# A change to a kernel

A Trainium2 kernel in Tile. Each change is traced through the code before it is run; then its result is given, and at the end why.

## The reference

~~~python
import math
import jax, jax.numpy as jnp
from jax import lax
import numpy as np
D_MODEL = 1024
BATCH = 1
SEQ = 2048
DEPTH = 1
MIX_WIDTH = D_MODEL
SB_WIDTH = D_MODEL // 2
SB_HEADS = 8
SB_HEAD_DIM = SB_WIDTH // SB_HEADS
POOL_WIDTH = MIX_WIDTH - SB_WIDTH
POOL_WINDOWS = (2, 4, 8, 16)
POOL_GROUPS = len(POOL_WINDOWS)
POOL_GROUP_DIM = POOL_WIDTH // POOL_GROUPS
IN_WIDTH = 3 * SB_WIDTH + POOL_WIDTH
D_FF = -(-8 * D_MODEL // (3 * 256)) * 256
Q_BLOCK = 128
N_MOD = 6
EPS = 1e-6
kernel_name = "hybrid_stickbreak_pool_block"
def rmsnorm(x, g):
    xf = x.astype(jnp.float32)
    y = xf * lax.rsqrt(jnp.mean(xf * xf, axis=-1, keepdims=True) + EPS)
    return (y * g.astype(jnp.float32)).astype(x.dtype)
def stick_breaking_attention(q, k, v):
    S = q.shape[2]
    inv_sqrt = 1.0 / math.sqrt(q.shape[-1])
    outs = []
    for i in range(S // Q_BLOCK):
        L = (i + 1) * Q_BLOCK
        qb = q[:, :, i * Q_BLOCK:L].astype(jnp.float32)
        kb = k[:, :, :L].astype(jnp.float32)
        vb = v[:, :, :L].astype(jnp.float32)
        z = jnp.einsum('bhqd,bhkd->bhqk', qb, kb) * inv_sqrt
        t_idx = i * Q_BLOCK + jnp.arange(Q_BLOCK)[:, None]
        s_idx = jnp.arange(L)[None, :]
        mask = s_idx < t_idx
        log1m = jnp.where(mask, -jax.nn.softplus(z), 0.0)
        after = lax.cumsum(log1m, axis=3, reverse=True) - log1m
        logw = jax.nn.log_sigmoid(z) + after
        w = jnp.where(mask, jnp.exp(jnp.where(mask, logw, 0.0)), 0.0)
        outs.append(jnp.einsum('bhqk,bhkd->bhqd', w, vb))
    return jnp.concatenate(outs, axis=2).astype(v.dtype)
def pooling_mixer(u, w_pool, pool_scale):
    B, S, P = u.shape
    uf = u.astype(jnp.float32)
    cs = jnp.concatenate([jnp.zeros((B, 1, P), jnp.float32), jnp.cumsum(uf, axis=1)], axis=1)
    t = jnp.arange(S)
    parts = []
    for g, win in enumerate(POOL_WINDOWS):
        sl = slice(g * POOL_GROUP_DIM, (g + 1) * POOL_GROUP_DIM)
        lo = jnp.maximum(t + 1 - win, 0)
        cnt = (t + 1 - lo).astype(jnp.float32)
        csg = cs[..., sl]
        mean = (csg[:, 1:] - csg[:, lo]) / cnt[None, :, None]
        parts.append(mean - uf[..., sl])
    pooled = jnp.stack(parts, axis=2)
    y = jnp.einsum('bsgc,gcd->bsgd', pooled, w_pool.astype(jnp.float32)).reshape(B, S, P)
    return (y * pool_scale.astype(jnp.float32)).astype(u.dtype)
def setup_inputs(seed: int = 0) -> dict:
    key = jax.random.key(seed)
    ks = jax.random.split(key, 16)
    f32 = jnp.float32
    def nrm(k, shape, fan_in):
        return jax.random.normal(k, shape, f32) * fan_in ** -0.5
    def gain(k):
        return 1.0 + 0.05 * jax.random.normal(k, (DEPTH, D_MODEL), f32)
    return {
        "x": jax.random.normal(ks[0], (BATCH, SEQ, D_MODEL), f32),
        "c": jax.random.normal(ks[1], (BATCH, D_MODEL), f32),
        "w_cond": nrm(ks[2], (DEPTH, D_MODEL, N_MOD * D_MODEL), D_MODEL),
        "b_cond": 0.01 * jax.random.normal(ks[3], (DEPTH, N_MOD * D_MODEL), f32),
        "g_mix_pre": gain(ks[4]),
        "g_mix_post": gain(ks[5]),
        "w_in": nrm(ks[6], (DEPTH, D_MODEL, IN_WIDTH), D_MODEL),
        "w_pool": nrm(ks[7], (DEPTH, POOL_GROUPS, POOL_GROUP_DIM, POOL_GROUP_DIM), POOL_GROUP_DIM),
        "pool_scale": 1.0 + 0.1 * jax.random.normal(ks[8], (DEPTH, POOL_WIDTH), f32),
        "w_out": nrm(ks[9], (DEPTH, MIX_WIDTH, D_MODEL), MIX_WIDTH),
        "g_ffn_pre": gain(ks[10]),
        "g_ffn_post": gain(ks[11]),
        "w_gate": nrm(ks[12], (DEPTH, D_MODEL, D_FF), D_MODEL),
        "w_up": nrm(ks[13], (DEPTH, D_MODEL, D_FF), D_MODEL),
        "w_down": nrm(ks[14], (DEPTH, D_FF, D_MODEL), D_FF),
    }
def reference(x, c, w_cond, b_cond, g_mix_pre, g_mix_post, w_in, w_pool, pool_scale,
              w_out, g_ffn_pre, g_ffn_post, w_gate, w_up, w_down):
    B, S, D = x.shape
    for l in range(DEPTH):
        mod = jax.nn.silu(c) @ w_cond[l] + b_cond[l]
        shift_m, scale_m, gate_m, shift_f, scale_f, gate_f = [
            m[:, None, :] for m in jnp.split(mod, N_MOD, axis=-1)]
        h = rmsnorm(x, g_mix_pre[l]) * (1.0 + scale_m) + shift_m
        proj = h @ w_in[l]
        q, k, v, u = jnp.split(proj, [SB_WIDTH, 2 * SB_WIDTH, 3 * SB_WIDTH], axis=-1)
        to_heads = lambda a: a.reshape(B, S, SB_HEADS, SB_HEAD_DIM).transpose(0, 2, 1, 3)
        attn = stick_breaking_attention(to_heads(q), to_heads(k), to_heads(v))
        attn = attn.transpose(0, 2, 1, 3).reshape(B, S, SB_WIDTH)
        pool = pooling_mixer(u, w_pool[l], pool_scale[l])
        mix = jnp.concatenate([attn, pool], axis=-1) @ w_out[l]
        x = x + gate_m * rmsnorm(mix, g_mix_post[l])
        h = rmsnorm(x, g_ffn_pre[l]) * (1.0 + scale_f) + shift_f
        f = (jax.nn.silu(h @ w_gate[l]) * (h @ w_up[l])) @ w_down[l]
        x = x + gate_f * rmsnorm(f, g_ffn_post[l])
    return x
_drawn_inputs = setup_inputs
def setup_inputs(seed=0):
    import zlib
    import numpy as np
    out = dict(_drawn_inputs(seed))
    spreads = {}
    factors = {'b_cond': 3.724}
    for name, (base, spread) in spreads.items():
        noise = np.random.default_rng([zlib.crc32(name.encode()), seed]).standard_normal(out[name].shape)
        drawn = base * np.exp(spread * noise) if base else spread * noise
        out[name] = __import__('jax').numpy.asarray(drawn.astype(out[name].dtype))
    for name, factor in factors.items():
        out[name] = (out[name] * factor).astype(out[name].dtype)
    return out
~~~

## The kernel

This version passes the check below. Parts that the changes do not touch are left out, as marked.

~~~python
import itertools
from contextlib import ExitStack
import concourse.bass as bass
import concourse.tile as tile
from concourse import mybir
from concourse.masks import make_identity
from concourse._compat import with_exitstack
F32 = mybir.dt.float32
F32R = mybir.dt.float32r
AF = mybir.ActivationFunctionType
ALU = mybir.AluOpType
ET = mybir.EngineType
PSUM = bass.MemoryType.PSUM
DRAM = bass.MemoryType.DRAM
P = 128
S = 2048
D = 1024
KC = D // P
HK = KC // 2
# ... lines 20 to 23 left out
DFF = 2816
NF = DFF // P
TB = 512
NTB = S // TB
NT = S // P
EPS = 1e-6
LAG = 2
OFF = 7
PRB = 6
# ... lines 33 to 38 stand in the diff
@with_exitstack
def block_kernel(ctx, tc, x, c, w_cond, b_cond, g_mix_pre, g_mix_post, w_in, w_pool,
                 pool_scale, w_out, g_ffn_pre, g_ffn_post, w_gate, w_up, w_down, out):
    nc = tc.nc
    xf = x[0]
# ... lines 44 to 47 left out
    def raw(ap):
        return ap.bitcast(F32)
    def split(hi, lo, src, low=nc.vector):
        nc.scalar.copy(hi, src)
        low.tensor_tensor(lo, src, raw(hi), ALU.subtract)
    def rows(w):
        return w.rearrange("(kc p) n -> p kc n", p=P)
    def mm3(ps, terms, first=True, last=True):
        n = len(terms)
        for i, ((lh, ll), (rh, rl)) in enumerate(terms):
            nc.tensor.matmul(ps, lh, rh, start=first and i == 0, stop=False)
            nc.tensor.matmul(ps, lh, rl, start=False, stop=False)
            nc.tensor.matmul(ps, ll, rh, start=False, stop=last and i == n - 1)
    def open_pool(stack, name, bufs=1, side=None):
# ... lines 62 to 65 left out
    def dt(name, shape):
        return dram.tile(shape, F32, tag=name, name=name)
    qd = [[dt(f"qd{i}_{tb}", [2, P, TB]) for tb in range(NTB)] for i in range(4)]
    kd = [[dt(f"kd{i}_{tb}", [2, P, TB]) for tb in range(NTB)] for i in range(4)]
    vd = [dt(f"vd{i}", [TB, HEADS, P]) for i in range(NTB)]
    mtd = [dt(f"mtd{i}", [KC, P, TB]) for i in range(NTB)]
    mld = [dt(f"mld{i}", [HK, P, TB]) for i in range(NTB)]
    x1d = [dt(f"x1d{i}", [P, D]) for i in range(NT)]
# ... lines 74 to 82 stand in the diff
    gfd = dt("gfd", [P, D])
    ident = const.tile([P, P], F32, tag="ident", name="ident")
    make_identity(nc, ident)
    mhalf = const.tile([P, 1], F32, tag="mhalf", name="mhalf")
    nc.vector.memset(mhalf, -0.5)
# ... lines 88 to 91 left out
        for tag, bufs, words in tags:
# ... lines 93 to 96 left out
    def ft(tag, name, shape=(P, TB)):
        return fx.tile(list(shape), F32, tag=tag, bufs=FT[tag], name=name)
    def rstd_of(pool, ss, name):
        v = pool.tile([P, 1], F32, tag="rs_v", bufs=2, name=f"{name}_v")
        nc.vector.tensor_scalar(v, ss, 1.0 / D, EPS, ALU.mult, ALU.add)
# ... lines 102 to 104 left out
    def modulated_t(pool, new_ps, xs, a, b, name):
        for half in range(2):
# ... lines 107 to 110 left out
            h32 = ft("tr", f"{name}_h{half}", (P, 4, P)) if pool is fx else pool.tile([P, 4, P], F32, tag="h32", bufs=8 if pool is op else 4, name=f"{name}_h{half}")
            for j in range(4):
# ... lines 113 to 116 left out
                else:
                    nc.vector.tensor_scalar(h32[:, j, :], pt[:, j * P:(j + 1) * P],
                                            a[:, kc:kc + 1], b[:, kc:kc + 1], ALU.mult, ALU.add)
            yield slice(4 * half, 4 * half + 4), h32
    ph1 = ExitStack()
    order = ExitStack()
    order.enter_context(tc.manual_schedule(engines={ET.PE, ET.Activation, ET.DVE, ET.Pool}))
# ... lines 124 to 129 left out
    turn = [0]
# ... lines 131 to 176 left out
        ps = t_ps(f"cp{part}")
# ... lines 178 to 183 left out
    def gate_part(acc, part, g_post, dst):
# ... lines 185 to 188 left out
        for _ in range(5):
            yield
        for half in range(2):
            cols = slice(half * TB, (half + 1) * TB)
# ... lines 193 to 206 left out
    def cond_sums(part, acc):
        for kc in range(KC):
# ... lines 209 to 212 left out
            else:
                nc.scalar.mul(wc, wc, cs[:, kc:kc + 1])
                other = wc if kc == 6 else other
# ... lines 216 to 227 left out
        for _ in range(1 if part in (2, 5) else 6):
# ... lines 229 to 245 left out
        for _ in end:
            yield
    def normed_rows(tb, j, xs=None):
# ... lines 249 to 266 left out
    def tokens(tb, k, cols=slice(0, TB)):
# ... lines 268 to 275 left out
    def put_tokens(tb, j, xs):
        hi, lo = ht[tb]
        cols = slice(j * P, (j + 1) * P)
# ... lines 279 to 298 left out
        pool, tag, bufs = (tokp, "e", 2) if tb < 2 else (wst, "e", 1)
# ... lines 300 to 308 left out
    def pool_ops(tb, ps, g):
# ... lines 310 to 314 left out
        def take():
            if m is None:
                nc.scalar.copy(u[:, 16:], ps)
            else:
                nc.scalar.mul(u[:, 16:], ps, 1.0 / win)
                nc.scalar.copy(m, ps)
            if tb == 2:
                nc.scalar.mul(u[:, 0:16], halo[g], 1.0 / win)
            else:
                nc.gpsimd.tensor_copy(u[:, 0:16], halo[g])
            nc.gpsimd.tensor_copy(halo[g], u[:, TB:TB + 16])
        yield take
        prev, step, ahead, n = u, 1, 1, 0
        while step < win:
# ... lines 329 to 331 left out
            prev, step, ahead, n = cur, 2 * step, ahead + 2 * step, n + 1
        if m is None:
            m = up.tile([P, TB], F32, tag="um", bufs=2, name=f"um{g}_{tb}")
        def mean():
# ... lines 336 to 340 left out
            if tb == 0:
                first = up.tile([P, 16], F32, tag="uf", name=f"uf{g}")
# ... lines 343 to 368 left out
        kind, m = chunk
# ... lines 370 to 386 left out
    def pieces(th, chunks, tasks, loaded):
        loaded = dict(enumerate(loaded))
        todo = {}
        for n in {n: 0 for n, _ in tasks if n not in loaded}:
            at = KC * [n for n, _ in tasks].index(n)
# ... lines 392 to 394 left out
        for at in sorted(at for at in todo if at < 0):
            for n, part in todo[at]:
                loaded[n] = chunk_load(chunks[n], th)
        for i, (n, tb) in enumerate(tasks):
            kind, m = chunks[n]
            ps = mm_ps(f"{kind}{m}_{tb}", attending)
            for k in range(KC):
# ... lines 402 to 405 left out
                mm3(ps, [((w[1][:, k, :], w[2][:, k, :]), tokens(tb, k))],
                    first=k == 0, last=k == KC - 1)
# ... lines 408 to 421 left out
    def take_chunk(chunk, tb, ps):
        kind, m = chunk
        if kind == "u":
            ops = pool_ops(tb, ps, m)
# ... lines 426 to 429 left out
    def v_pieces(wvs, pool):
        for tb in (1, 0, 2, 3):
            for j in range(4):
# ... lines 433 to 435 left out
                cols = slice(j * P, (j + 1) * P)
                for k in range(KC):
                    mm3(ps, [(tokens(tb, k, cols), (wvs[0][:, k, :], wvs[1][:, k, :]))],
                        first=k == 0, last=k == KC - 1)
# ... lines 440 to 453 left out
        for n, _ in enumerate(main):
# ... lines 455 to 458 left out
        for ops, _, _ in sides:
# ... lines 460 to 469 left out
    loaded = []
# ... lines 471 to 501 left out
        for half in range(2):
# ... lines 503 to 511 left out
    def columns(ps, src, first=0, by=None, start=None):
        by = ones[0:src.shape[0], 0:1] if by is None else by
# ... lines 514 to 516 left out
    def sums_end(half, ps):
        ks = slice(4 * half, 4 * half + 4)
        both, rest = (t.rearrange("p (m k) -> p m k", m=2)[:, :, ks] for t in (sumsq, colv[:, 0:2 * KC]))
# ... lines 520 to 524 left out
    def modulate(tb, kc, src, lows=()):
# ... lines 526 to 528 left out
        nc.scalar.activation(hi, src, AF.Identity, bias=b, scale=a)
# ... lines 530 to 549 left out
        if (n, tb) not in first_ps:
            first_ps[n, tb] = first_banks.get((n, tb), z_ps)(f"first{n}_{tb}")
        ps = first_ps[n, tb]
# ... lines 553 to 561 left out
    sums = z_ps("am")
# ... lines 563 to 571 left out
    loaded.append(chunk_load(chunks[2], 0, [tokp.tile([P, KC, P], F32R, tag="xs", name=f"third{n}") for n in "hl"], new_acc(1).rearrange("p (k n) -> p k n", k=KC)))
# ... lines 573 to 642 left out
    loaded.append(chunk_load(chunks[3], 0, [tokp.tile([P, KC, P], F32R, tag="xt", name=f"fourth{n}") for n in "hl"]))
# ... lines 644 to 666 left out
    rest = rest_of_cond()
# ... lines 668 to 682 left out
    def v_weight_ops():
        for _ in rest:
# ... lines 685 to 689 left out
        for j in range(4):
            cols = slice(j * P, (j + 1) * P)
# ... lines 692 to 714 left out
    def out_weight_ops():
# ... lines 716 to 718 left out
        def load(i):
            k, half = jobs[i]
            nc.sync.dma_start(w32[:, i % KC], w_out[k * P:(k + 1) * P, half * TB:(half + 1) * TB])
# ... lines 722 to 727 left out
        for _ in range(6):
# ... lines 729 to 788 left out
        h, tb, sc = u
# ... lines 790 to 819 left out
        h, tb, sc = u
# ... lines 821 to 830 left out
    def values_step(u, b, wh, wl, lo0):
        h, tb, sc = u
        hp, j = h // 2, h % 2
        first = sc == tb and b == 0
        last = sc == 0 and b == 3
# ... lines 836 to 848 left out
        h, tb, sc = u
# ... lines 850 to 872 left out
    for _ in range(START // 2):
# ... lines 874 to 888 left out
    def banks(*order):
        return bank_cycle(*(BANKS[i] for i in order))
    f_ps = banks(*range(8))
    low_ps = None
    def mix_load(T):
        tb, cols = T // 4, slice((T % 4) * P, (T % 4 + 1) * P)
# ... lines 895 to 917 left out
        for half in range(2):
# ... lines 919 to 921 left out
    def mix_products(T, mh, ml):
        pss = []
        for nh in range(2):
            cs2 = slice(nh * TB, (nh + 1) * TB)
            pss.append(f_ps(f"mix{T}_{nh}"))
            for k in range(KC):
                mm3(pss[nh], [((mh[:, k, :], ml[:, k, :]), (wo[k][0][:, cs2], wo[k][1][:, cs2]))],
                    first=k == 0, last=k == KC - 1)
# ... lines 930 to 944 left out
    for n in range(len(steps) + OFF):
        late_values = len(waiting) > LAG and waiting[0][0][1] == waiting[0][0][2] and waiting[0][1] == 0
        if len(waiting) > LAG and not late_values:
            values_step(*waiting.pop(0))
# ... lines 949 to 959 left out
        if late_values:
            values_step(*waiting.pop(0))
        goal = min(START, START // 2 + n) + (N_PIECES - START) * spent / (4 * sum(area[:END]))
        while fill is not None and taken < goal:
            taken += 1
            if next(fill, 0) == 0:
                fill = None
        if small and (n > len(steps) if fill is None and len(small) == 1 else n % POOL_EVERY == 0):
            run_small()
        for pool, here in ((hb, not wo and taken >= HB_FREE), (ha, len(wo) == 4 and fill is None)):
# ... lines 970 to 977 left out
        if n in FIRST_SPLITS:
            products.append(mix_products(*mix_split(*firsts.pop(0))))
# ... lines 980 to 983 left out
        elif n >= len(steps) - EARLY_PIECES and products:
# ... lines 985 to 990 left out
    order.close()
    ph1.close()
    ring = open_pool(ctx, "ring", bufs=RB)
    SBT = S // 2
    NTS = SBT // P
    HF = NF // 2
    used = [0]
    def operand(name):
        used[0] += 1
        pool = fx if fx is not None and used[0] % (RB + 1) == 0 else ring
        return [pool.tile([P, TB], F32R, tag=f"w{n}", bufs=1 if pool is fx else RB, name=f"{name}_{n}") for n in "hl"]
# ... lines 1002 to 1008 stand in the diff
        nc.scalar.copy(hi, src)
        n = 1
        for d in src.shape[1:]:
            n *= d
        both = low_ps("rounded")[:, 0:n]
        if len(src.shape) == 3:
            both = both.rearrange("p (a b) -> p a b", a=src.shape[1])
        nc.scalar.copy(both, raw(hi))
        nc.vector.tensor_tensor(lo, src, both, ALU.subtract)
    def put(pair, cols, src, by=split):
        by(*(t[:, :, cols] for t in pair), src)
    def inner_tiles(p, pool, *names):
        r = {}
        for n in names:
            if n == "y22":
                t = pool.tile([P, 2, 2, TB], F32R, tag=n, bufs=1, name=f"{n}{p}")
                r[n] = (t[:, 0], t[:, 1])
            else:
                r[n] = tuple(pool.tile([P, HK, TB], F32R, tag=f"{n}{l}", bufs=1, name=f"{n}{p}{l}") for l in "hl")
        return r
    def inner_sums(y, i, low, high, by):
        cols = slice(i * P, (i + 1) * P)
        put(y["ya"], cols, low, by)
        yield
# ... lines 1033 to 1039 stand in the diff
        nc.gpsimd.tensor_tensor(x21, x21, x22, ALU.subtract)
        yield
        yield
        put(y["v32"], cols, high, by)
        yield
        put(y["v14"], cols, low, by)
        yield
    def pair_of(pool, tag, name):
        return tuple(pool.tile([P, HK, TB], F32R, tag=f"{tag}{l}", bufs=1, name=f"{name}{l}") for l in "hl")
    h2st, b22st = ExitStack(), ExitStack()
    ops, ys, opools = {}, {}, {}
    opools["0"] = open_pool(h2st, "ops0")
    ys["p1"] = inner_tiles("p1", opools["0"], "ya", "v14", "v32", "y22")
# ... lines 1053 to 1057 left out
    def after_mix(T):
        pss = mixed.pop(T)
# ... lines 1060 to 1066 left out
        halves = [slice(nh * TB, (nh + 1) * TB) for nh in range(2)]
# ... lines 1068 to 1071 left out
        for nh in range(2):
            nc.vector.scalar_tensor_tensor(x1[:, halves[nh]], pss[nh], r, gm[:, halves[nh]], ALU.mult, ALU.mult)
# ... lines 1074 to 1078 left out
    def ffn_rows(T, xt, x1):
        s2 = op.tile([P, 1], F32, tag="s2", name=f"s2_{T}")
        nc.scalar.activation(xt, x1, AF.Square, accum_out=s2)
        r2 = rstd_of(op, s2, f"fr{T}")
# ... lines 1083 to 1085 left out
        def scale():
            xs = ft("gf", f"x1s{T}", (P, D))
# ... lines 1088 to 1095 left out
    def put_h2(T, xs, pool=None):
# ... lines 1097 to 1100 left out
        i = T % NTS
        for kcs, h32 in modulated_t(pool or op, low_ps or f_ps, xs, mods["af"], mods["bf"], f"f{T}"):
            nc.sync.dma_start(h2d[T][:, kcs, :], h32)
            if i < HK and kcs.start == 0:
                if T < NTS:
                    held_rows[i] = h32
                else:
                    waiting_sums.append(inner_sums(ys["p1"], i, held_rows[i], h32, split))
    steps = []
    class Step:
        def __init__(self, pairs, split, mm, take=()):
            self.pairs, self.split, self.mm, self.take, self.ahead = pairs, split, mm, list(take), []
    def raw_tile(pool, n, name, shape):
        tag = f"w32{int(n)}"
        return ft(tag, f"{name}_32{int(n)}", shape) if pool is fx else pool.tile(list(shape), F32, tag=tag, bufs=1, name=f"{name}_32{int(n)}")
    def raw_pair(pool, name, shape):
        return [raw_tile(pool, n, name, shape) for n in range(2)]
    def later(steps_on, do):
        takes.setdefault(n + steps_on, []).append(do)
    def rows_of(src, k0, f):
        return rows(src)[:, k0:k0 + HK, f * P:(f + 1) * P]
    def inner(q, j):
        p = f"p{q + 1}"
        name = f"{p}_{j}"
# ... lines 1125 to 1141 stand in the diff
            if n not in st:
                st[n] = ft("sr", f"{name}_{n}")
            return st[n]
        def s12():
            t, g, u = sum_tile("s12"), st["g"], st["u"]
            nc.gpsimd.tensor_tensor(t[:, one], u[:, one], u[:, two], ALU.add)
            nc.gpsimd.tensor_tensor(t[:, two], t[:, one], g[:, one], ALU.subtract)
        def s34():
            t, g, u = sum_tile("s34"), st["g"], st["u"]
            nc.gpsimd.tensor_tensor(t[:, one], g[:, one], u[:, one], ALU.subtract)
            nc.gpsimd.tensor_tensor(t[:, two], g[:, two], st["s12"][:, two], ALU.subtract)
        def step(w, part, v, vpart, bank, after, split_first=True):
            def split_w():
                if split_first:
                    pair = operand(f"{name}_{w}")
                    cols = two if w == "u" else slice(0, TB)
                    split_by_bank(*(t[:, cols] for t in pair), st[w][:, cols])
                    st[w + "r"] = [x.rearrange("p (k n) -> p k n", k=HK) for x in pair]
            def mm():
                st[bank] = (e_ps if bank in "de" else p_ps)(f"{bank}{name}")
                (wh, wl), (th, tl) = st[w + "r"], ys[p][v]
                mm3(st[bank], [((wh[:, 2 * part + k, :], wl[:, 2 * part + k, :]), (th[:, 2 * vpart + k, :], tl[:, 2 * vpart + k, :]))
                               for k in range(2)])
            return Step(1, split_w, mm, [(1, do) for do in after])
        def keep(kind, sb, t):
            nc.sync.dma_start(pd[sb][:, j, 2 * q + kind, :], t)
        def done(kind, sb, ps, rest):
            t = ft("s", f"{name}_c{kind}{sb}")
            nc.vector.tensor_tensor(t, ps, rest, ALU.add)
            later(2, lambda: keep(kind, sb, t))
        def take_p1():
# ... lines 1173 to 1179 stand in the diff
            st["u2"] = ft("u2", f"u2{name}")
            nc.vector.tensor_tensor(st["u2"], st["f"], st["p1"], ALU.add)
            if q:
                nc.vector.tensor_tensor(st["u4"], st["e"], st["u2"], ALU.add)
            else:
                nc.gpsimd.tensor_tensor(st["u4"], st["u4"], st["u2"], ALU.add)
        def take_p7():
            st["u3"] = ft("u3", f"u3{name}")
            nc.vector.tensor_tensor(st["u3"], st["h"], st["u2"], ALU.add)
        r = [step("g", 0, "ya", 0, "a", [take_p1]),
             step("s12", 0, "v14", 0, "e", [take_p5]),
             step("s12", 1, "v32", 1, "f", [take_p6], False),
             step("g", 1, "ya", 1, "b", [lambda: done(0, 0, st["b"], st["p1"])], False),
             step("s34", 0, "v32", 0, "h", [take_p7, lambda: done(1, 1, st["e"], st["u3"])]),
             step("u", 1, "v14", 1, "i", [lambda: done(1, 0, st["i"], st["u3"])]),
             step("s34", 1, "y22", 0, "d", [lambda: done(0, 1, st["d"], st["u4"])], False)]
        r[0].ahead = [({1: 9, 2: 12}.get(m, 14), load), (5 if m == 1 else 8, s12), (4 if m == 1 else 7, s34)]
        return r
    def matrix(kind, src, sb, j, at, take):
        name = f"{kind}{sb}_{j}"
        st = {}
        turn_back = sb == 1 and at == 0
        SUMS = ("s2", "s3", "s1", "s4")
        def load(i):
            f = j + i * HF
            w32 = raw_tile(ring if kind == "g" else fx, i, name, (P, KC, P))
            if turn_back:
                nc.scalar.dma_start(w32.rearrange("p (i k) n -> p i (k n)", i=2), sd[kind][:, 2 * i:2 * i + 2, :])
                st[SUMS[2 * i]], st[SUMS[2 * i + 1]] = (w32[:, k:k + HK, :].rearrange("p k n -> p (k n)") for k in (0, HK))
                return
            nc.sync.dma_start(w32, rows(src)[:, :, f * P:(f + 1) * P])
            st[("a11", "s1")[i]], st[("a12", "a22")[i]] = (w32[:, k:k + HK, :].rearrange("p k n -> p (k n)") for k in (0, HK))
        def load0():
# ... lines 1213 to 1222 stand in the diff
        def s3():
            st["s3"] = ft("sr", f"{name}_s3")
            nc.gpsimd.tensor_tensor(st["s3"], st["a11"], st["s1"], ALU.subtract)
        def s1():
            nc.gpsimd.tensor_tensor(st["s1"], st["s1"], st["a22"], ALU.add)
        def s2():
            st["s2"] = ft("sr", f"{name}_s2")
            nc.gpsimd.tensor_tensor(st["s2"], st["a22"], st["s3"], ALU.subtract)
        def s4():
            st["s4"] = ft("sr", f"{name}_s4")
            nc.gpsimd.tensor_tensor(st["s4"], st["a12"], st["s2"], ALU.subtract)
        def plus(tag, ps, rest):
# ... lines 1235 to 1246 stand in the diff
        def step(w, t, after, late=1):
            def split_w():
                h, l = operand(f"{name}_{w}")
                (split if turn_back else split_by_bank)(h, l, st[w])
                st[w + "r"] = [x.rearrange("p (k n) -> p k n", k=HK) for x in (h, l)]
            def mm():
                st["ps", w] = ps = g_ps(f"{t}_{name}")
                (wh, wl), (th, tl) = st[w + "r"], ops[t]
                mm3(ps, [((wh[:, k, :], wl[:, k, :]), (th[:, k, :], tl[:, k, :])) for k in range(HK)])
                return ps
            s = Step(1, split_w, mm)
            s.take = [(late, lambda: after(st["ps", w]))]
            return s
# ... lines 1260 to 1304 stand in the diff
            a11, a12, a22 = ss[0, 0], ss[1, 0], ss[1, 1]
            s3, s2, s4 = (ft("gs", f"g{n}{sb}_{j}") for n in ("s3", "s2", "s4"))
            def sums():
                for n, t, x, y, op in (("s3", s3, a11, s, ALU.subtract), ("s1", s, s, a22, ALU.add),
                                       ("s2", s2, s, a11, ALU.subtract), ("s4", s4, a12, s2, ALU.subtract)):
                    nc.gpsimd.tensor_tensor(t, x, y, op)
                    later(2, lambda n=n, t=t: keep(n, t))
                    yield
            if at == HF - 1:
                slow.append(sums())
                return
            for _ in sums():
# ... lines 1317 to 1322 stand in the diff
                               ("t1", b22, b22, b11, ALU.subtract), ("t4", b21, b21, b11, ALU.subtract)):
            eng.tensor_tensor(t, x, y, op)
            yield n, t
    def down_sums(j):
        st = []
        def load():
            for i, n0 in ((j, 0), (j, TB), (j + HF, 0), (j + HF, TB)):
                st.append(ft("tr", f"wd{i}_{n0}"))
                nc.sync.dma_start(st[-1], w_down[i * P:(i + 1) * P, n0:n0 + TB])
            st.append(combine(nc.gpsimd, *st))
        def one():
# ... lines 1334 to 1347 stand in the diff
            for T, tag in ((i, "gs"), (NTS + i, "cu")):
                r.append(ft(tag, f"y{T}_raw", (P, HK, P)))
                nc.sync.dma_start(r[-1], h2d[T][:, HK:KC, :])
            return r
        yield
# ... lines 1353 to 1355 left out
        nxt = load(0)
        yield
        yield
        put_h2(*late.pop(0), fx)
# ... lines 1360 to 1362 left out
        ys["p2"] = inner_tiles("p2", opools["0r"], "ya")
        ys["p2"].update(inner_tiles("p2", opools["0b"], "v14", "v32", "y22"))
        yield
        for i in range(HK):
            now, nxt = nxt, load(i + 1) if i + 1 < HK else None
            yield
# ... lines 1369 to 1430 stand in the diff
        slots = ["s"] * 4 + ["u2", "u2", "u3", "u3"]
        wd_rows = w_down.rearrange("(i j p) n -> i p j n", p=P, i=2)
        quads = []
        def start():
            st["gf"] = gf = ft("gf", f"gf{sb}", (P, D))
            nc.sync.dma_start(gf, gfd)
            st["ss"] = sumsq.rearrange("p (r h) -> p r h", h=2)
            for n in ("v", "u"):
                st[n] = [ft(slots.pop(0), f"y{sb}_{n}{i}") for i in range(HK)]
        def add_block(ps, i, j, g, w):
            cols = slice(i * P, (i + 1) * P)
            mm3(ps, [((g[0][:, cols], g[1][:, cols]), w)], first=j == 0, last=j == HF - 1)
        def phase(n, a, b, parts, held=0):
# ... lines 1444 to 1449 left out
            def chunk(j):
                name = f"{sb}{n}_{j}"
                def load_g():
                    m = min(QF, HF - held - j)
# ... lines 1454 to 1457 left out
                def load_w():
                    ph["w", j] = t = ft("tr", f"w{name}")
                    nc.sync.dma_start(t, src[:, j, :])
                def split_gw():
                    pairs = []
                    for kind, s in (("g", ph["gq", j // QF][j % QF // 2][:, j % QF % 2, :]), ("w", ph["w", j])):
                        pair = operand(f"{kind}{name}")
                        split(*pair, s)
                        pairs.append(pair)
                    ph[j] = pairs
                def mm():
                    if j == 0:
                        ph["ps"] = [d_ps[sb](f"dn{sb}{n}_{i}") for i in range(HK)]
# ... lines 1471 to 1473 left out
                if j % QF == 0:
                    s.ahead.append((5, load_g))
# ... lines 1476 to 1497 left out
            if held:
                def tail(i):
# ... lines 1500 to 1502 left out
                    total, weigh, bank, other = parts
# ... lines 1504 to 1510 left out
        def add(t, ps, rest):
            nc.vector.tensor_tensor(t, ps, rest, ALU.add)
        def square(t, row, half, junk):
            nc.scalar.activation(junk, t, AF.Square, scale=D ** -0.5, accum_out=st["ss"][:, row, half:half + 1])
        def half_done(t, row, half, junk, eng=nc.gpsimd):
            square(t, row, half, junk)
            eng.tensor_tensor(t, t, st["gf"][:, half * TB:(half + 1) * TB], ALU.mult)
# ... lines 1518 to 1532 left out
        def store(row, half, src, queue):
            T = sb * NTS + row
            queue.dma_start(of[T * P:(T + 1) * P, half * TB:(half + 1) * TB], src)
        def last_finish(row, half, t, src, cut, queue=nc.sync):
# ... lines 1537 to 1543 left out
        def finish(row, c):
            r = st["ss"][:, row, 0:1]
            T = sb * NTS + row
# ... lines 1547 to 1587 left out
        def p4_end(i, ps):
            finish(HK + i, (st["v"][i], st["c", HK + i]))
            if not sb:
                fetch((HK + i + 2) % NTS)
# ... lines 1592 to 1597 left out
        def last_parts(kind, half, row):
# ... lines 1599 to 1601 left out
            def weigh(i, ps):
# ... lines 1603 to 1605 left out
                nc.vector.tensor_tensor(ps, ps, st["gf"][:, half * TB:(half + 1) * TB], ALU.mult)
            def bank(i, ps):
                last_finish(row(i), half, st[kind][i], ps, TB)
            def other(i, ps):
                c = st["c", row(i)]
                last_finish(row(i), 1 - half, c, c, *{HK - 2: (TB // 2, nc.scalar), HK - 1: (TB,)}.get(row(i), (0,)))
            return [total, weigh, bank, other]
# ... lines 1613 to 1618 left out
        for n, a, b, parts in (
                ("p1", "a11", "b11", [p1]),
                ("p2", "a12", "b21", [p2, lambda i, ps: first_half_done(i, ps)]),
                ("p6", "s2", "t2", [p6]),
                ("p7", "s3", "t3", [p7]),
                ("p5", "s1", "t1", [p6, p5, p5_done]),
                ("p4", "a22", "t4", p4_parts),
                ("p3", "s4", "b22", p3_parts)):
            r += phase(n, a, b, parts, HELD if sb and n == "p3" else 0)
        r[0].ahead.append((0, start))
        return r
# ... lines 1630 to 1637 stand in the diff
            h2st.close()
            b22st.close()
            h2st = ExitStack()
            opools["1"] = open_pool(h2st, "ops1")
            ops = new_ops(opools["1"], 1, MAIN)
        def last():
            h2st.close()
# ... lines 1645 to 1667 stand in the diff
            d[0].ahead.insert(0, (0, last if sb else switch))
            if sb == 0:
                at[token_operands] = len(r) + 1
            r += d
        return r, {n: f for f, n in at.items()}, at[rest_operands] + 14
    steps, sides, DENSE = halves()
    ahead = {}
    for n, s in enumerate(steps):
        for k, do in s.ahead:
            ahead.setdefault(max(n - k, -1), []).append(do)
    split_to = 0
    def split_up_to(n):
        nonlocal split_to
        while split_to < len(steps) and sum(s.pairs for s in steps[n:split_to + 1]) <= PAIRS:
            steps[split_to].split()
            split_to += 1
    late, last_x = [], []
    def produce(T):
        nonlocal fx, split_to
        if T == SEQUENCE[-2]:
            ahead[-1].pop(0)()
        if T == SEQUENCE[-1]:
            while split_to < 6:
                steps[split_to].split()
# ... lines 1692 to 1699 left out
        if T == SEQUENCE[-2]:
            for _ in range(2):
                ahead[-1].pop(0)()
        if T == SEQUENCE[-1]:
            hts.close()
            fx = open_pool(ctx, "fx", side="right")
            for tag, bufs in FT.items():
# ... lines 1707 to 1709 left out
                fx.tile([P, D if tag in ("gf", "w320", "w321") else TB], F32, tag=tag, bufs=bufs, name=f"first_{tag}")
            ahead[-1].pop(0)()
# ... lines 1712 to 1720 left out
    low_ps = banks(6, 7)
# ... lines 1722 to 1730 left out
    for do in ahead.pop(-1):
# ... lines 1732 to 1740 left out
        for do in ahead.get(n, []):
            do()
        s.ps = s.mm()
# ... lines 1744 to 1754 left out
        for do in takes.pop(n, []):
            do()
        next_side()
        for k, do in s.take:
            takes.setdefault(n + k, []).append(do)
    for n in sorted(takes):
        for do in takes[n]:
# ... lines 1762 to 1767 left out
def kernel(**inputs):
# ... lines 1769 to 1772 left out
    arrays, args = {}, []
    for name in _INS:
        a = _np.ascontiguousarray(inputs[name])
        arrays[f"in_{name}_dram"] = a
        args.append(nc.dram_tensor(f"in_{name}_dram", a.shape, mybir.dt.from_np(a.dtype), kind="ExternalInput").ap())
# ... lines 1778 to 1782 left out
~~~

## The check

Each version is built for the chip and then run in the instruction-level simulator with its race detector on. The run must end, and the outputs must be finite and agree with the reference within bounds. A version can fail by a data race, a semaphore race, a deadlock, NaN or inf, wrong values, a read of memory that it has not written, or a refusal by the build. The simulator fills memory that was never written with NaN and refuses most reads of bytes that still belong to an earlier tile. Tile gives a tile its slot at its first write; tiles of one tag take their slots in the order in which the code first writes them, while other ready work may be reordered; a deadlock over slots is found when the kernel is built.

## Change 1, to the kernel above

~~~diff
--- before.py
+++ after.py
@@ -33,6 +33,8 @@
 FT = {"tr": 4, "gs": 3, "u4": 1, "gf": 1, "sr": 4, "s": 6, "u2": 2, "w320": 1, "u3": 2, "w321": 1, "p1": 1, "cu": 2}
 PAIRS, HELD = 6, 4
 HELD_AT = (20, 12)
+NQ = 3
+DOWN_AT = (10, 22, 34, 46, 58, 82, 106, 130, 156, 176, 196)
 RB = PAIRS - 1
 LOAD_AT = (-24, -8)
 SPLIT_AT = ((-14, -11, -8, -5), (-8, -6, -4, -2))
@@ -74,9 +76,8 @@
     h2d = [dt(f"h2d{i}", [P, KC, P]) for i in range(NT)]
     ga = [{n: dt(f"ga{sb}{n}", [P, NF // 2, TB]) for n in ("a11", "a12", "s1", "s2", "s3", "s4", "a22")} for sb in range(2)]
     f0d = [dt(f"f0d{i}", [P, TB]) for i in range(NT // 2)]
-    lated = [dt(f"late{i}", [P, 4, P]) for i in range(4)]
     sd = {kind: dt(f"sd{kind}", [P, 4, TB]) for kind in "gu"}
-    pd = [dt(f"pd{sb}", [P, NF // 2, 4, TB]) for sb in range(2)]
+    pd = [dt(f"pd{sb}", [P, NF // 2, 2 * NQ, TB]) for sb in range(2)]
     td = {n: dt(f"td{n}", [P, NF // 2, TB]) for n in ("t1", "t2", "t3", "t4")}
     wod = [dt(f"wod{k}", [2, P, D]) for k in range(KC)]
     gmd = dt("gmd", [P, D])
@@ -1002,7 +1003,7 @@
     def new_ops(pool, sb, names):
         return {n: (pool.tile([P, HK, TB], F32R, tag=f"{n}h", bufs=1, name=f"{n}h{sb}"),
                     pool.tile([P, HK, TB], F32R, tag=f"{n}l", bufs=1, name=f"{n}l{sb}")) for n in names}
-    MAIN = ("t2", "t3", "t1", "t4", "b22")
+    MAIN = ("t2", "t3", "t1", "b22")
     def split_by_bank(hi, lo, src):
         if low_ps is None:
             return split(hi, lo, src)
@@ -1033,7 +1034,7 @@
         put(y["y22"], cols, high[:, 2:4], by)
         yield
         (x11, x21), (x12, x22) = ((t[:, 0:2], t[:, 2:4]) for t in (low, high))
-        nc.vector.tensor_tensor(x11, x12, x11, ALU.subtract)
+        (nc.vector if by is split else nc.gpsimd).tensor_tensor(x11, x12, x11, ALU.subtract)
         nc.gpsimd.tensor_tensor(x12, x22, x12, ALU.subtract)
         yield
         nc.gpsimd.tensor_tensor(x22, x22, x11, ALU.subtract)
@@ -1125,17 +1126,17 @@
         m = HF * q + j
         st = {}
         def load():
-            turn = 0 if m == 1 else (2 * HF - 2 - m) % 4
+            turn = 0 if m == 1 else (NQ * HF - 2 - m) % 4
             if m == 0:
                 st["g"], st["u"], st["s12"], st["s34"] = (t[:, n] for t in raw_pair(ring, name, (P, 2, TB)) for n in range(2))
             else:
-                if m == 2 * HF - 1:
-                    w = opools["0"].tile([P, 4, TB], F32, tag="y22", bufs=1, name=f"{name}_32")
+                if m == NQ * HF - 1:
+                    w = opools["0b"].tile([P, 4, TB], F32, tag="y22", bufs=1, name=f"{name}_32")
                 else:
                     w = raw_tile(ring if turn > 1 else fx, turn % 2 == 0, name, (P, 2, TB))
                 st["g"], st["u"] = w[:, 0], w[:, 1]
             for n, src in (("g", w_gate), ("u", w_up)):
-                (nc.scalar if m in (2, 5) else nc.sync).dma_start(st[n].rearrange("p (k n) -> p k n", k=HK), rows_of(src, q * HK, j))
+                (nc.scalar if m in (4, 5) else nc.sync).dma_start(st[n].rearrange("p (k n) -> p k n", k=HK), rows_of(src, min(q, 1) * HK, j + q // 2 * HF))
         half = TB // 2
         one, two = slice(0, half), slice(half, TB)
         def sum_tile(n):
@@ -1173,7 +1174,7 @@
             st["p1"] = ft("p1", f"p1{name}")
             nc.scalar.copy(st["p1"], st["a"])
         def take_p5():
-            st["u4"] = t = ft("gf" if m and m % 2 == 0 else "u4", f"u4{name}")
+            st["u4"] = t = ft("gf" if not q and m and m % 2 == 0 else "u4", f"u4{name}")
             if not q:
                 nc.scalar.copy(t, st["e"])
         def take_p6():
@@ -1213,10 +1214,6 @@
             load(0)
         def load1():
             load(1)
-        def load_a22():
-            t = ft("sr", f"{name}_a22", (P, HK, P))
-            nc.scalar.dma_start(t, rows_of(src, HK, j + HF))
-            st["a22"] = t.rearrange("p k n -> p (k n)")
         def store_sums():
             for i, n in enumerate(SUMS):
                 nc.sync.dma_start(sd[kind][:, i, :], st[n])
@@ -1235,12 +1232,19 @@
             t = ft("tr" if turn_back else "gs" if tag == "u4" and kind == "u" and sb == at == 0 else tag, f"{tag}{name}")
             nc.vector.tensor_tensor(t, ps, rest, ALU.add)
             return t
-        def first_two():
-            return (px[sb, j][:, n + int(kind == "u")] for n in (0, 2))
+        def first(q):
+            return px[sb, j][q // 2][:, q % 2 * 2 + int(kind == "u")]
+        banked = {}
+        def to_bank(q):
+            if low_ps is not None:
+                banked[q] = low_ps(f"p{q}{name}")
+                nc.scalar.copy(banked[q], first(q))
         def take_p6(ps):
-            st["u2"] = plus("u2", ps, next(first_two()))
+            st["u2"] = plus("u2", ps, first(0))
+            take(0, 0, banked.get(0), first(1), first(0))
         def take_p7(ps):
             st["u3"] = plus("u3", ps, st["u2"])
+            take(1, 0, banked.get(2), st["u3"], first(2))
         def take_p5(ps):
             take(1, 1, ps, st["u3"])
             st["u4"] = plus("u4", ps, st["u2"])
@@ -1260,45 +1264,52 @@
         r = [step("s2", "t2", take_p6),
              step("s3", "t3", take_p7),
              step("s1", "t1", take_p5),
-             step("a22", "t4", lambda ps: take(1, 0, ps, st["u3"]), 4 if turn_back else 1),
              step("s4", "b22", lambda ps: take(0, 1, ps, st["u4"]))]
-        r[0].take.append((2 if turn_back else 1, lambda: take(0, 0, *first_two())))
         if turn_back:
-            r.insert(0, r.pop(3))
-            ahead = ((9, load_a22), (7, load0), (5, load1)) if kind == "g" else ((12, load_a22), (8, load0), (7, load1))
+            ahead = ((7, load0), (5, load1)) if kind == "g" else ((7, load0), (6, load1))
         elif sb == at == 0:
-            ahead = ((18, load0), (16, load1), (8, s3), (7, s2), (6, s1), (5, s4)) if kind == "g" else ((18, load0), (16, load1), (8, s3), (7, s2), (6, s1), (5, s4))
+            ahead = ((18, load0), (16, load1), (8, s3), (7, s2), (6, s1), (5, s4))
         elif at == 1 and kind == "g":
-            ahead = ((10 if sb else 13, load0), (10 if sb else 8, load1), (6, s3), (5, s2), (4, s1), (3, s4))
+            ahead = ((8 if sb else 11, load0), (8 if sb else 10, load1), (6, s3), (5, s2), (4, s1), (3, s4))
         else:
-            ahead = ((11 if sb and at == 1 else 13, load0), (11, load1), (7, s3), (6, s2), (5, s1), (4, s4))
+            ahead = ((10, load0), (9, load1), (7, s3), (6, s2), (5, s1), (4, s4))
         r[0].ahead = list(ahead)
         if not sb and at == HF - 1:
             r[0].ahead.append((2, store_sums))
+        r[0].ahead.append((0, lambda: to_bank(0)))
+        r[1].ahead.append((0, lambda: to_bank(2)))
         return r
     px = {}
     def first_products_load(sb, j):
         if sb:
-            t = opools["1"].tile([P, 4, TB], F32, tag="px", bufs=2, name=f"px1_{j}")
-        elif j == 0:
-            t = opools["0"].tile([P, 4, TB], F32, tag="y22", bufs=1, name="px0_0")
-        else:
-            t = opools["0b"].tile([P, 4, TB], F32, tag=("v32l", "v32h")[j % 2], bufs=1, name=f"px0_{j}")
-        px[sb, j] = t
-        nc.sync.dma_start(t, pd[sb][:, j])
+            t = opools["1"].tile([P, 2 * NQ, TB], F32, tag="px", bufs=2, name=f"px1_{j}")
+            px[sb, j] = t[:, 0:4], t[:, 4:6]
+            nc.sync.dma_start(t, pd[sb][:, j])
+            return
+        tag = ("v14l", "v14h")[j % 2]
+        px[sb, j] = [opools["0" if j else "0b"].tile([P, 4, TB], F32, tag=tag if j else "y22", bufs=1, name=f"px0_{j}")]
+        nc.sync.dma_start(px[sb, j][0], pd[sb][:, j, 0:4])
+    def third_products_load(j):
+        t = opools["0"].tile([P, 4, TB], F32, tag=("v32h", "v32l")[j % 2], bufs=1, name=f"px2_{j}")[:, 0:2]
+        px[0, j].append(t)
+        nc.sync.dma_start(t, pd[0][:, j, 4:6])
     def gate_up(sb, j, at):
         ss = {}
-        def take_gate(i, tb, ps, rest):
+        def take_gate(i, tb, ps, rest, other=None):
             s = ss[i, tb] = ft("s", f"s{sb}_{j}_{i}{tb}")
-            nc.vector.tensor_tensor(s, ps, rest, ALU.add)
+            nc.vector.tensor_tensor(s, other if ps is None else ps, rest, ALU.add)
             nc.scalar.activation(s, s, AF.Silu)
         def keep(n, s):
             nc.sync.dma_start(ga[sb][n][:, j, :], s)
-        def take_up(i, tb, ps, rest):
+        def take_up(i, tb, ps, rest, other=None):
             s = ss[i, tb]
-            u = ft("cu", f"cu{sb}_{j}_{i}{tb}")
-            nc.vector.tensor_tensor(u, ps, rest, ALU.add)
-            nc.gpsimd.tensor_tensor(s, s, u, ALU.mult)
+            if ps is None:
+                u = ft("cu", f"cu{sb}_{j}_{i}{tb}")
+                nc.vector.tensor_tensor(u, other, rest, ALU.add)
+                nc.gpsimd.tensor_tensor(s, s, u, ALU.mult)
+            else:
+                nc.vector.tensor_tensor(ps, ps, rest, ALU.add)
+                nc.vector.tensor_tensor(s, s, ps, ALU.mult)
             if (i, tb) != (0, 1):
                 later(2, lambda: keep({(0, 0): "a11", (1, 1): "a22", (1, 0): "a12"}[i, tb], s))
                 return
@@ -1317,6 +1328,8 @@
                 pass
         g, u = matrix("g", w_gate, sb, j, at, take_gate), matrix("u", w_up, sb, j, at, take_up)
         g[0].ahead.insert(0, (8, lambda: first_products_load(sb, j)))
+        if not sb:
+            g[0].ahead.insert(1, (8 if j else 2, lambda: third_products_load(j)))
         return g[:3] + u[:3] + g[3:] + u[3:] if sb == at == 0 else g + u
     def combine(eng, b11, b12, b21, b22):
         for n, t, x, y, op in (("t3", b12, b22, b12, ALU.subtract), ("t2", b11, b12, b11, ALU.add),
@@ -1334,14 +1347,6 @@
             k, t = next(st[4])
             later(2, lambda: nc.sync.dma_start(td[k][:, j, :], t))
         return [load] + [one] * 4
-    def raw_tokens(tags, sb, i):
-        r = []
-        for n, tag in enumerate(tags):
-            t = ft(tag, f"hs{sb}_{i}_{n}", (P, HK, P))
-            half, k = n % 2, n // 2 * HK
-            nc.sync.dma_start(t, h2d[sb * NTS + half * HK + i][:, k:k + HK, :])
-            r.append(t)
-        return r
     def second_operands():
         def load(i):
             r = []
@@ -1369,62 +1374,84 @@
             for _ in inner_sums(ys["p2"], i, *now, split_by_bank):
                 yield
                 yield
+    def token_part(n, T0, tag, i):
+        t = ft(tag, f"hs{T0}_{i}_{n}", (P, HK, P))
+        nc.sync.dma_start(t, h2d[T0 + n % 2 * HK + i][:, n // 2 * HK:(n // 2 + 1) * HK, :])
+        return t
+    def third_operands():
+        ys["p3"] = inner_tiles("p3", opools["0"], "ya", "v14", "v32", "y22")
+        plan, raw, last, sums = {}, {}, {}, {}
+        def at(k, do):
+            plan.setdefault(k, []).append(do)
+        def load(u, n):
+            raw[u, n] = token_part(n, u % 2 * NTS, ("cu", "cu", "gf")[u % 3] if n == 2 else "gs", u // 2)
+        def add(u, n, x, y, op):
+            nc.gpsimd.tensor_tensor(raw[u, n], raw[u, x], raw[u, y], op)
+        def more(i):
+            if i not in sums:
+                sums[i] = inner_sums(ys["p3"], i, raw[2 * i, 2], raw[2 * i + 1, 2], split_by_bank)
+            next(sums[i], 0)
+        for u in range(2 * HK):
+            t = 6 + 8 * u
+            for n, k in zip((3, 1, 0, 2), (6, 5, 4, 4)):
+                at(t - k if u else 0, lambda u=u, n=n: load(u, n))
+            for k, args in enumerate(((1, 3, 1, ALU.subtract), (0, 1, 0, ALU.add), (2, 2, 0, ALU.subtract))):
+                at(t + k, lambda u=u, args=args: add(u, *args))
+            if u % 2:
+                for k in range(8):
+                    at(t + 3 + k, lambda i=u // 2: more(i))
+        for k in range(max(plan) + 1):
+            for do in plan.get(k, ()):
+                do()
+            yield
     def main_operands():
-        for n, tag in (("t2", "ya"), ("t3", "v14"), ("t1", "v32")):
-            ops[n] = pair_of(opools["0"], tag, n)
+        for n, pool, tag in (("t2", "0r", "ya"), ("t3", "0b", "v14"), ("t1", "0b", "v32")):
+            ops[n] = pair_of(opools[pool], tag, n)
         raw = {}
         def load(i, n):
-            raw[i, n] = t = ft("cu" if n == 2 else "gs", f"hs0_{i}_{n}", (P, HK, P))
-            nc.sync.dma_start(t, h2d[n % 2 * HK + i][:, n // 2 * HK:(n // 2 + 1) * HK, :])
-        order = (1, 0, 3, 2)
+            raw[i, n] = token_part(n, 0, "gs", i)
+        order = (1, 0, 3)
         for n in order:
             load(0, n)
-        for _ in range(5):
+        for _ in range(6):
             yield
         for i in range(HK):
             cols = slice(i * P, (i + 1) * P)
             done, coming = [], list(order) if i + 1 < HK else []
-            for at, (n, t) in enumerate(itertools.chain(combine(nc.gpsimd, *(raw[i, k] for k in range(4))), [(None, None)] * 2)):
+            sums = itertools.islice(combine(nc.gpsimd, raw[i, 0], raw[i, 1], None, raw[i, 3]), 3)
+            for at, (n, t) in enumerate(itertools.chain(sums, [(None, None)] * 2)):
                 if done:
                     put(*done.pop(), split_by_bank)
-                if n == "t4":
-                    later(2, lambda i=i, t=t: nc.sync.dma_start(lated[i], t))
-                elif n:
+                if n:
                     done.append((ops[n], cols, t))
                 if at > 1 and coming:
                     load(i + 1, coming.pop(0))
                 yield
                 yield
             if i + 1 < HK:
-                for _ in range(3):
+                for _ in range(5):
                     yield
     def rest_operands():
-        ops["b22"] = pair_of(opools["0r"], "ya", "b22")
-        ops["t4"] = pair_of(opools["0b"], "v14", "t4")
-        loaded = {}
-        for n, tags in (("b22", ("gs", "gs", "gs", "gf")), ("t4", ["tr"] * 4)):
-            for i, tag in enumerate(tags):
-                t = loaded[n, i] = ft(tag, f"{n}{i}_raw", (P, HK, P))
-                nc.sync.dma_start(t, lated[i] if n == "t4" else h2d[HK + i][:, HK:KC, :])
-        yield
-        yield
-        for n in ("b22", "t4"):
-            for i in range(HK):
-                put(ops[n], slice(i * P, (i + 1) * P), loaded[n, i])
-                if i % 2:
-                    yield
+        ops["b22"] = pair_of(opools["0"], "ya", "b22")
+        loaded = [token_part(3, 0, tag, i) for i, tag in enumerate(("gs", "gs", "gs", "gf"))]
+        yield
+        yield
+        yield
+        for i in range(HK):
+            put(ops["b22"], slice(i * P, (i + 1) * P), loaded[i], split_by_bank)
+            yield
     def token_operands():
-        raw = raw_tokens(["sr"] * 4, 1, 0)
+        raw = [token_part(n, NTS, "sr", 0) for n in (0, 1, 3)]
         yield
         for i in range(HK):
             cols = slice(i * P, (i + 1) * P)
-            put(ops["b22"], cols, raw[3])
+            put(ops["b22"], cols, raw[2])
             yield
-            for n, t in combine(nc.gpsimd, *raw):
+            for n, t in itertools.islice(combine(nc.gpsimd, raw[0], raw[1], None, raw[2]), 3):
                 yield
                 put(ops[n], cols, t)
             if i + 1 < HK:
-                raw = raw_tokens(["sr"] * 4, 1, i + 1)
+                raw = [token_part(n, NTS, "sr", i + 1) for n in (0, 1, 3)]
                 yield
     def down(sb, dn):
         st = {}
@@ -1630,8 +1657,8 @@
     dnst = ExitStack()
     pools = {}
     p_ps, e_ps = banks(4, 2, 3, 1), banks(5, 0)
-    g_ps = banks(4, 2, 3, 0, 1, 5)
-    d_ps = banks(6, 7, 3, 0, 1, 5, 4, 2), banks(4, 2, 1, 5, 6, 7, 3, 0)
+    g_ps = banks(2, 3, 5, 4, 0)
+    d_ps = banks(6, 7, 1, 4, 0, 5, 3, 2), banks(0, 5, 3, 2, 6, 7, 1, 4)
     def halves():
         def switch():
             nonlocal ops, h2st
@@ -1645,23 +1672,28 @@
             pools[1] = open_pool(dnst, "dn1")
         def back(first):
             nonlocal g_ps, low_ps
-            g_ps, low_ps = (banks(1, 5, 4, 2, 6), None) if first else (banks(7, 3, 0, 1, 5, 6), banks(4, 2))
+            g_ps, low_ps = (banks(0, 5, 3), None) if first else (banks(2, 6, 7, 1, 4), banks(0, 5, 3))
+        def main():
+            nonlocal low_ps
+            low_ps = banks(6, 7, 1)
         r, at, left = [], {}, []
-        for q in range(2):
-            at[second_operands if q == 0 else main_operands] = len(r)
+        for q in range(NQ):
+            at[(second_operands, third_operands, main_operands)[q]] = len(r)
             for j in range(HF):
                 s = inner(q, j)
                 r += s[:1] + left + s[1:6]
                 left = s[6:]
         at[rest_operands] = len(r) - 2
-        for i in range(HF):
+        for i, k in enumerate(DOWN_AT):
             for n, op in zip((0, 6, 7, 8, 9), down_sums(i)):
-                r[10 + 12 * i + n].ahead.append((0, op))
+                r[k + n].ahead.append((0, op))
         for sb in range(2):
             for n in range(HF):
                 s = gate_up(sb, (n - 1) % HF if sb else n, n)
+                if not sb and not n:
+                    s[0].ahead.insert(0, (0, main))
                 if sb and n < 2:
-                    s[0].ahead.append((0 if n == 0 else 5, lambda n=n: back(n == 0)))
+                    s[0].ahead.insert(0, (0 if n == 0 else 5, lambda n=n: back(n == 0)))
                 r += s[:1] + left + s[1:]
                 left = []
             d = down(sb, lambda sb=sb: pools[sb])
~~~

### Trace

1. Hunks in order.
   - Constants: `NQ = 3` and `DOWN_AT` (11 entries) are added. `lated` goes and `pd` widens from 4 to 6 planes.
   - `MAIN` loses `t4`. `inner_sums` picks DVE or Pool for `x11`.
   - `inner`: the last-m tile moves to `0b`/`y22`, q=2 weight rows are added, and the `u4` tag changes.
   - `matrix`: `load_a22` and the `a22` step go. `first`, `to_bank` and new `take` calls arrive, along with new ahead distances.
   - `first_products_load` and `third_products_load` use the `y22`, `v14*` and `v32*` tags.
   - `gate_up`: `take_gate` and `take_up` gain `other`, and `take_up` writes into `ps`.
   - Operand makers: `token_part` and `third_operands` are new; `main`, `rest` and `token` are rewritten.
   - Banks: `g_ps`, `d_ps`, `back` and `main` change. `halves` loops over three q.

2. `inner` with q=2. `rows_of(src, min(q, 1) * HK, j + q // 2 * HF)` gives k rows 4..7 and column block j+11, which is a22. With q=0 it gives rows 0..3, block j; with q=1, rows 4..7, block j. So the third product must be a22 times t4. `keep` writes `pd[sb][:, j, 2 * q + kind, :]`, at most index 5, and `pd` has 2*3 = 6 planes. This closes in bounds.

3. Does `third_operands` form t4? Piece 0 is b11, 1 is b12, 2 is b21, 3 is b22. The three adds give raw1 = b22-b12 (t3), raw0 = t3+b11 (t2) and raw2 = b21-t2 (t4), the same forms as `combine`. Each u has its own half through `u % 2 * NTS`. The last entry is t=62 plus 10 = 72, so there are 73 yields, and q=1 has 77 steps. `gs` takes three pieces per u, matching its 3 buffers. `inner_sums` is first called for i=0 at t=14+3, after both t4 sums are emitted. Closed.

4. In `main_operands` and `token_operands`, b21 is `None`. `islice(..., 3)` stops after t3, t2 and t1, so the tuple holding None is never used in an instruction. t1 overwrites b22; `token_operands` emits `put(ops["b22"], cols, raw[2])` first, and `rest_operands` reloads b22 from `h2d[HK + i][:, HK:KC]`. Closed.

5. Slots around the end of q=2. The first j has 6 steps and each later one 7, so q=1 starts at step 76, q=2 at 153, m=32 at 223 and the first gate step at 230.
   - `third_products_load(0)` is issued at 230-2 = 228 into `v32h`, before the `h` matmul at 228 reads the old v32. Does that lock? The DMA waits for the release of the old tile, whose last reader, the matmul, needs weights loaded long before and nothing from this DMA. No cycle shows.
   - `px0_0` at 222 takes `0b`/`y22` after m=32's weights, under the same reasoning.
   - `px0_1` at 231 takes `v14h`, last read at 229.

6. Plane lookup: `px[sb, j][q // 2][:, q % 2 * 2 + int(kind == "u")]`. For q=0, list item 0, planes 0 and 1; q=1, item 0, planes 2 and 3; q=2, item 1, planes 0 and 1, which came from `pd` 4:6. For sb=1 the split `t[:, 0:4], t[:, 4:6]` agrees. For sb=0, j=0, item 1 is appended at 228 and read from step 230. Closed. Space: px1 grows by 2 x 4 KiB, while `MAIN` gives back a pair of 8 KiB tiles, so the second-half pool does not grow from these.

7. `to_bank` copies an SBUF plane to a PSUM bank on ScalarE, which the Trainium skill's PSUM page allows in fp32. `take(0, 0, banked.get(0), first(1), first(0))` gives p1+p2, and `take(1, 0, banked.get(2), st["u3"], first(2))` gives p4+u3, the right C21 with t4 = b21-t2. Where `low_ps` is None, `banked` is empty and `other` stands in on SBUF.

8. The new `take_up` with a PSUM operand:
   `nc.vector.tensor_tensor(ps, ps, rest, ALU.add)`
   `nc.vector.tensor_tensor(s, s, ps, ALU.mult)`
   Each has one PSUM input and fp32 data, so it is legal for VectorE under the same page. But it changes `ps`. Does anything use that bank afterwards? For the two `banked` calls, `banked[0]` and `banked[2]` have no later reader. For the step `s4`, `take(0, 1, ps, st["u4"])` is the last use. The remaining call is in `take_p5`:
   `take(1, 1, ps, st["u3"])`
   `st["u4"] = plus("u4", ps, st["u2"])`
   `plus` runs `nc.vector.tensor_tensor(t, ps, rest, ALU.add)` on the same `ps` after the `take`.

9. Trace of that for kind u, sb=0, j=0. The bank holds p5. `take` is `take_up` with i=1, tb=1 and `ps` not None, so the else branch runs: ps becomes p5+u3, then s(1,1) is multiplied by it, which is correct for C22. Next `plus` reads the bank and forms u4 = p5+u3+u2. The needed value is p5+u2, as the inner version shows (`u4` is e plus `u2`). Both are accesses to one tile, so Tile orders the read after the write; every schedule gives the same wrong number. The removed form wrote the sum to a separate `cu` tile and left `ps` intact.

10. Can the gate side or another line repair it? For kind g, `take_gate` writes only `s`, so its u4 is right. For kind u, the step `s4` ends in `take(0, 1, ps, st["u4"])`, giving p3+p5+u2+u3 in place of p3+p5+u2. The excess u3 = p1+p6+p7 is of the size of an up projection entry, not rounding. It enters every j (11 of them) and both sb, so the up values of blocks (0,1) are wrong: the first 11 column blocks of d_ff for the second 512 tokens of each half. They multiply silu(gate), become `s` and pass through `a12`, `s2` and `s4` to `w_down`, so the output is wrong. All values stay finite.

11. Remaining places. `DOWN_AT` has 11 entries for HF=11 and ends at 196+9 = 205, inside 230 steps. u4 for q>=1 always uses the one `u4` slot: the `d` step's take of the previous j is at offset 2 and the next `u4` write at offset 4, so it closes. `gf` is free for u=2 and u=5 since only q=0 now puts u4 there. The `low_ps` rotation of three banks can hold `banked` one step; its release is the DVE add at the next step, which needs only earlier splits, so no cycle appears. `bank_cycle` itself is left out.

12. Weighing. No build refusal, uninitialised read or lock follows from the printed lines. The in-place add before `plus("u4", ps, ...)` is certain on every schedule and nothing undoes it. The forecast is a run that ends with finite but wrong outputs.

Verdict before the run: it gives wrong values (chance of passing: 4 in 100).

### Result

The version gave wrong values.

~~~text
output 0 (1, 2048, 1024): relative error 2.458e-01 (under 2e-2 is asked for); farthest at (0, 1857, 716): 4.507922649383545 for -0.6421176791191101
~~~

## Trying a fix

Steps 8 to 10 found this fault. The message's farthest point, token 1857, lies in the second half's second 512 tokens, and 2.458e-01 fits the excess `u3` on the up side. A repair must form `u4` from untouched p5; reordering `take_p5` keeps the in-bank `take_up`.

~~~diff
--- before.py
+++ after.py
@@ -1247,6 +1247,6 @@
             take(1, 0, banked.get(2), st["u3"], first(2))
         def take_p5(ps):
+            st["u4"] = plus("u4", ps, st["u2"])
             take(1, 1, ps, st["u3"])
-            st["u4"] = plus("u4", ps, st["u2"])
         def step(w, t, after, late=1):
             def split_w():
~~~

`plus` now reads p5 before `take_up` overwrites the bank, so `u4` is p5+u2 and block (1,1) still gets p5+u3. No tile, bank or byte is added. Each tag keeps its order of first writes, since `plus` and `take` write different tags here. The remaining risk is a second wrong value hidden behind the first, in the new third product or its left-out surroundings; the planes and operand sums traced give no sign of one. Chance of passing: 91 in 100.

The patched version passed the check.

The run shows that values now agree and that no race or lock appeared; the patched version was not run on a chip. The patch cures the fault: in `take_p5` the bank is read before it is overwritten. It keeps the in-bank add, the third product and the new banks. Restoring the `cu` tile in `take_up` is another place to mend, but would undo part of the change.

## Why change 1 failed

The deciding rule comes from the code: a value must be read before it is overwritten in place. In the kernel before the change `take_up` wrote its sum to a separate `cu` tile, so `plus` could safely come second.

Tile orders the two accesses, and the Trainium skill's PSUM page lets VectorE write fp32 there, so a chip would compute the same wrong numbers (not run).

The trace in hindsight. Steps 8 and 9 decided it: they listed the callers of the in-place add and found the later `plus` on the same `ps`. Step 10 placed the damage rightly but has one false detail: the wrong `s` is `ss[0, 1]`, while `a12` is `ss[1, 0]` and stays right; the error goes on through `s3`, `s1`, `s2` and `s4`, so the forecast stands. Step 6 is two steps early: item 1 is first read by `to_bank(2)` at step 232, since the last `d` step sits at 231, which does no harm. Step 11 names the DVE add as the release of a `banked` bank, which holds for the gate side only: on the up side the last use is the multiply `nc.vector.tensor_tensor(s, s, ps, ALU.mult)`, which also needs the gate's `s`. The gate steps come before the matching up steps, so no cycle follows from it.

The first result closes the doubts about a lock, a refusal or an unwritten read, since the run ended with finite values. The patched version keeps the bank and slot changes and passes. Step 3, in setting 73 yields against 77 steps, leaned on the unprinted `next_side` driver, and step 11 leaned on it and on the unprinted `bank_cycle`.

To carry over. When a change makes a helper write its result back into an operand it used to only read, list every caller and check whether any reads that operand after the call.
